# A change to a kernel

A Trainium2 kernel in Tile. Each change is traced through the code before it is run; then its result is given, and at the end why.

## The inputs

From the reference program:

~~~python
D_MODEL = 1024
BATCH = 1
SEQ = 256
DEPTH = 2
CONV_DIM = 512
CONV_WIDTH = 3
NSA_HEADS = 8
NSA_GROUPS = 2
HEADS_PER_GROUP = NSA_HEADS // NSA_GROUPS
HEAD_DIM = 64
ROT_DIM = HEAD_DIM // 4
ROPE_THETA = 500000.0
CMP_BLOCK = 32
CMP_STRIDE = 16
CMP_HIDDEN = 256
SLC_BLOCK = 64
N_SELECT = 16
WINDOW = 512
MEM_LEN = 256
MEM_HEADS = 4
MEM_HEAD_DIM = 128
D_FF = 2816
Q_BLOCK = 128
EPS = 1e-6
NEG = -1e30
BIG = 1e30
SPLIT_SIZES = (CONV_DIM, CONV_DIM, CONV_DIM, NSA_HEADS * HEAD_DIM, 6 * NSA_GROUPS * HEAD_DIM, 3 * NSA_HEADS, MEM_HEADS * MEM_HEAD_DIM, 3 * D_MODEL)
MIX_IN = 3 * CONV_DIM + NSA_HEADS * HEAD_DIM + 6 * NSA_GROUPS * HEAD_DIM + 3 * NSA_HEADS + MEM_HEADS * MEM_HEAD_DIM + 3 * D_MODEL
kernel_name = 'hybrid_conv_nsa_memory_macaron_block'
~~~

The reference program's inputs, by name, type and shape:

~~~text
x: float32 [1, 256, 1024]
mem: float32 [1, 256, 1024]
positions: int32 [1, 256]
ffn1_norm_pre: float32 [2, 1024]
ffn1_norm_post: float32 [2, 1024]
ffn1_w_in: float32 [2, 1024, 5632]
ffn1_w_out: float32 [2, 2816, 1024]
mix_norm_pre: float32 [2, 1024]
mix_norm_post: float32 [2, 1024]
mem_norm: float32 [2, 1024]
w_mix_in: float32 [2, 1024, 6424]
conv_w: float32 [2, 3, 512]
cmp_pos_k: float32 [2, 32, 64]
cmp_pos_v: float32 [2, 32, 64]
cmp_k_w1: float32 [2, 2048, 256]
cmp_k_b1: float32 [2, 256]
cmp_k_w2: float32 [2, 256, 64]
cmp_v_w1: float32 [2, 2048, 256]
cmp_v_b1: float32 [2, 256]
cmp_v_w2: float32 [2, 256, 64]
w_mem_kv: float32 [2, 1024, 1024]
w_branch_conv: float32 [2, 512, 1024]
w_branch_nsa: float32 [2, 512, 1024]
w_branch_mem: float32 [2, 512, 1024]
w_mix_out: float32 [2, 1024, 1024]
ffn2_norm_pre: float32 [2, 1024]
ffn2_norm_post: float32 [2, 1024]
ffn2_w_in: float32 [2, 1024, 5632]
ffn2_w_out: float32 [2, 2816, 1024]
~~~

## The kernel

This version passes the check below. Parts that the changes do not touch are left out, as marked.

~~~python
import math
from contextlib import ExitStack
import concourse.bass as bass
import concourse.tile as tile
from concourse import mybir
from concourse._compat import with_exitstack
from concourse.masks import make_identity
import concourse._compat as _compat
def _warn_once_fixed(msg, *args, **kwargs):
    kwargs.pop("level", None)
    pass
_compat.warn_once_per_call_stack = _warn_once_fixed
_compat.log.warn_once_per_call_stack = _warn_once_fixed
try:
    import concourse.bass as _b
    _b.log.warn_once_per_call_stack = _warn_once_fixed
except Exception:
    pass
F32 = mybir.dt.float32
F32R = mybir.dt.float32r
I32 = mybir.dt.int32
AF = mybir.ActivationFunctionType
OP = mybir.AluOpType
AX = mybir.AxisListType
P = 128
D = 1024
DEPTH = 2
DFF = 2816
EPS = 1e-6
NEG = -1e30
LEAD = 4
AHEAD = 4
LOADS = 7
WBUFS = 8
MBUFS = 7
ORDER = 0, 2, 1
ATT_0 = 6
STEPS = 1
START = 2
TAIL = 3
WARM = 7, 2, 2
FIRST = 2
FRONT = True
GAINS = 2
RAWBUFS = 4
GBUFS = 19
TBUFS = 8
ABUFS = 6
LANES = 4
NORM_B, NORM_C = 1, 1
AWAY, BACK, SPLIT = 1, 4, 12
DBUFS = 8
CMP = 4
ATT_A, ATT_B, ATT_C, ATT_D, ATT_T = 1, 3, 2, 5, 10
CHAINS = 3, 5
STAGED = 8
PACE, PACED = 9, ("nsa", "memory")
PRE = ("ffn1_norm_pre", "mix_norm_pre", "ffn2_norm_pre", "mem_norm")
INV_FREQ = [float.fromhex(v) for v in (
    "0x1.0p+0", "0x1.8d275ep-3", "0x1.341190p-5", "0x1.ddee9cp-8",
    "0x1.72ba44p-10", "0x1.1f91f0p-12", "0x1.be2188p-15", "0x1.5a0f4ep-17")]
def _pieces(value, bits, count):
    out = []
    for _ in range(count):
        e = math.floor(math.log2(abs(value)))
        q = 2.0 ** (e - bits + 1)
        piece = math.floor(value / q) * q
        out.append(piece)
        value -= piece
        if value == 0.0:
            break
    return out
class Nothing:
    def __getattr__(self, name):
        return self
    def __call__(self, *args, **kwargs):
        return self
    def __getitem__(self, key):
        return self
    def __iter__(self):
        return iter((1, 1))
def view(ap, off, dims):
    if isinstance(ap, Nothing):
        return ap
    return bass.AP(tensor=ap.tensor, offset=ap.offset + off, ap=[list(ap.ap[0])] + [list(d) for d in dims])
def f32(ap):
    return ap.bitcast(F32)
def trunk_kernel(tc: tile.TileContext, a, out: bass.AP):
    with ExitStack() as ctx:
        def pool(name, bufs, **kw):
            return ctx.enter_context(tc.tile_pool(name=name, bufs=bufs, **kw))
# ... lines 92 to 101 left out
def program(nc, pools, a, out, plan):
# ... lines 103 to 105 left out
    class Small:
        @staticmethod
        def tile(shape, dt, name, bufs=None):
            n = 1
            for d in shape[1:]:
                n *= d
            if bufs is not None:
                return sp_pool.tile(shape, dt, name=name, bufs=bufs)
            if n <= 8:
                return sp_pool.tile(shape, dt, name=name, tag="n", bufs=24)
            return sp_pool.tile(shape, dt, name=name, tag="m", bufs=MBUFS)
    sp = Small
    def bank(name):
        return psa.tile([P, 512], F32, name=name, tag="a")
    def tbank():
        return pst.tile([P, 512], F32, name="pt", tag="t")
    def gtile(name, dt=F32):
        return gp.tile([P, 1024], dt, name=name, tag="g")
    def ttile(name, dt=F32):
        return tp.tile([P, 520], dt, name=name, tag="tmp")
    x = [consts.tile([P, D], F32, name=f"x{t}") for t in range(2)]
    idle = ttile("idle", F32R)
    nc.vector.memset(f32(idle[:, :512]), 0.0)
    def keep_clock(count):
        ps = bank("idle")
        for _ in range(count):
            nc.tensor.matmul(ps, lhsT=idle[:, :P], rhs=idle[:, :512], start=True, stop=True)
    if WARM[0]:
        keep_clock(WARM[0])
    first = consts.tile([16, P], F32, name="first")
    nc.scalar.dma_start(first, a[PRE[0]].rearrange("l (k p) -> (l k) p", p=P))
    for half in range(2):
        sl = slice(half * 512, (half + 1) * 512)
        nc.sync.dma_start(x[0][:, sl], a["x"][0, 0:P, sl])
    ident = consts.tile([P, P], F32, name="ident")
    if not dry:
        make_identity(nc, ident)
    ident_r = consts.tile([P, P], F32R, name="ident_r")
    nc.vector.tensor_copy(ident_r, ident)
    mhalf = consts.tile([P, 1], F32, name="mhalf")
    nc.gpsimd.memset(mhalf, -0.5)
    gT = consts.tile([P, 64], F32, name="gT")
    gt_ps = tbank()
    nc.tensor.transpose(gt_ps[:, :16], first, ident[0:16, 0:16])
    nc.vector.tensor_copy(gT[:, 0:16], gt_ps[:, :16])
    def other_gains():
        rest = ttile("rest")
        for i in range(3):
            nc.gpsimd.dma_start(rest[i * 16:(i + 1) * 16, 0:P], a[PRE[i + 1]].rearrange("l (k p) -> (l k) p", p=P))
        def turn():
            pt = tbank()
            nc.tensor.transpose(pt[:, :48], rest[0:48, 0:P], ident[0:48, 0:48])
            nc.vector.tensor_copy(gT[:, 16:64], pt[:, :48])
        later(STAGED, turn)
    now = [0]
    order, found, ready = [], {}, {}
    free = {"raw": RAWBUFS, "w": WBUFS, "g": GAINS}
    loads, splits = [], []
    deferred = []
    serial = [0]
    def ask(kind, key, parts=None):
        if dry:
            if key not in found:
                found[key] = [now[0], kind, key, parts, 0]
                order.append(found[key])
            found[key][4] += 1
            return nc if kind == "g" else [nc, nc]
        if key not in ready:
            fetch(key)
        return ready[key]
    def unit(key, parts):
        hi, lo = ask("w", key, parts)
        later(0, lambda: drop("w", key))
        return hi, lo
    def drop(kind, key):
        if not dry:
            left[key] -= 1
            if left[key] == 0:
                free[kind] += 1
    def gain(name, l, t):
        return ask("g", (name, l, t))
    def load(item):
        _, kind, key, parts, _ = item
        if kind == "g":
            free["g"] -= 1
            g = gbp.tile([P, D], F32, name="gB")
            nc.sync.dma_start(g, a[key[0]][key[1]].partition_broadcast(P))
            ready[key] = g
            return
        free["raw"] -= 1
        raw = rawp.tile([P, 1024], F32, name="raw")
        segments = []
        for off, step, name, l, k0, nk, c0, n, gains in parts:
            dims = [[step, nk], [1, n]] if nk > 1 else [[1, n]]
            if name == "w_branch_nsa":
                for g in range(2):
                    src = a[name][l, g * 256 + k0 * 64:g * 256 + (k0 + nk) * 64, c0:c0 + n]
                    if nk > 1:
                        src = src.rearrange("(i d) n -> d i n", d=64)
                    nc.sync.dma_start(view(raw[g * 64:(g + 1) * 64], off, dims), src)
            elif step < 0:
                dims = [[n, 2], [1, n]]
                src = a[name][l, k0 * P:(k0 + 1) * P, :].rearrange("p (h c) -> p h c", h=2)[:, :, c0:c0 + n]
                nc.sync.dma_start(view(raw, off, dims), src)
                segments.append([off + n, n, None if gains is None else gain_col(gains, l, k0)])
            else:
                src = a[name][l, k0 * P:(k0 + nk) * P, c0:c0 + n]
                if nk > 1:
                    src = src.rearrange("(k p) n -> p k n", p=P)
                nc.sync.dma_start(view(raw, off, dims), src)
            for i in range(nk):
                segments.append([off + i * step, n, None if gains is None else gain_col(gains, l, k0 + i)])
        segments.sort(key=lambda v: v[0])
        merged = []
        for seg in segments:
            if merged and merged[-1][2] == seg[2] and merged[-1][0] + merged[-1][1] == seg[0]:
                merged[-1][1] += seg[1]
            else:
                merged.append(seg)
        splits.append((item, raw, merged))
    def split_unit():
        item, raw, segments = splits.pop(0)
        free["w"] -= 1
        hi = wp.tile([P, 1024], F32R, name="whi")
        lo = wp.tile([P, 1024], F32R, name="wlo")
        for off, n, col in segments:
            h, w, v = hi[:, off:off + n], lo[:, off:off + n], raw[:, off:off + n]
            if col is None:
                nc.scalar.copy(h, v)
                nc.vector.tensor_sub(w, v, f32(h))
            else:
                g = gT[:, col:col + 1]
                nc.scalar.activation(h, v, AF.Copy, scale=g)
                nc.vector.scalar_tensor_tensor(w, v, g, f32(h), op0=OP.mult, op1=OP.subtract)
        ready[item[2]] = [hi, lo]
        free["raw"] += 1
    def gain_col(name, l, k):
        return PRE.index(name) * 16 + l * 8 + k
    def prefetch():
        if dry:
            return
        while splits and splits[0][0][0] <= now[0] + AHEAD and free["w"] > 0:
            split_unit()
        if now[0] == 0 and not prologue:
            prologue.append(True)
            for _ in range(FIRST):
                load(loads.pop(0))
            nc.sync.dma_start(x[1], a["x"][0, P:2 * P, :])
        room = {"raw": True, "g": True}
        for item in list(loads):
            if item[0] > now[0] + LOADS or not any(room.values()):
                break
            kind = "g" if item[1] == "g" else "raw"
            room[kind] = room[kind] and free[kind] > 0
            if room[kind]:
                load(item)
                loads.remove(item)
    def fetch(key):
        while key not in ready:
            if splits and (splits[0][0][2] == key or free["raw"] == 0):
                split_unit()
            else:
                item = loads.pop(0)
                if item[1] == "g" and item[2] != key:
                    raise RuntimeError(f"no room for {key} before {item[2]}")
                load(item)
                if item[1] != "g":
                    continue
    def advance():
        now[0] += 1
        for item in sorted([d for d in deferred if d[0] <= now[0]], key=lambda d: d[:2]):
            deferred.remove(item)
            item[2]()
        prefetch()
    def later(delay, fn):
        serial[0] += 1
        deferred.append((now[0] + delay, serial[0], fn))
    prologue = []
    left = {}
    if not dry:
        loads.extend(plan)
        left.update({item[2]: item[4] for item in plan})
    def mm3(ps, xh, xl, wh, wl, start, stop, skip=False):
        nc.tensor.matmul(ps, lhsT=xh, rhs=wh, start=start, stop=False, skip_group_check=skip)
        nc.tensor.matmul(ps, lhsT=xh, rhs=wl, start=False, stop=False, skip_group_check=skip)
        nc.tensor.matmul(ps, lhsT=xl, rhs=wh, start=False, stop=stop, skip_group_check=skip)
    def product(hT, name, l, cols, gains):
        ps = [bank("acc") for _ in cols]
        for k in range(8):
            parts = [(0, -1, name, l, k, 1, cols[0][0], cols[0][1], gains)]
            hi, lo = unit((name, l, cols[0][0], k), parts)
            off = 0
            for (_, n), p in zip(cols, ps):
                mm3(p[:, :n], hT[0][:, k], hT[1][:, k], hi[:, off:off + n], lo[:, off:off + n], k == 0, k == 7)
                off += n
            yield 0
        return ps
    def product2(ps, x2, hi, lo, n, k0, first, last):
        for kk in range(2):
            k = k0 + kk
            mm3(ps[:, :n], x2[0][:, k], x2[1][:, k], hi[:, kk * n:(kk + 1) * n], lo[:, kk * n:(kk + 1) * n],
                first and kk == 0, last and kk == 1)
    def halves(hT, name, l, parts, gains):
        ps = bank("acc")
        width = sum(n for _, n in parts)
        for u in range(4):
            hi, lo = unit((name, l, parts[0][0], u), [(i * n, width, name, l, 2 * u, 2, c, n, gains)
                                                      for i, (c, n) in enumerate(parts)])
            product2(ps, hT, hi, lo, width, 2 * u, u == 0, u == 3)
            yield 0
        return ps
    def evac_split(hi, lo, ps, scale=None):
        if scale is None:
            nc.scalar.copy(hi, ps)
            nc.vector.tensor_sub(lo, ps, f32(hi))
        else:
            nc.scalar.activation(hi, ps, AF.Copy, scale=scale)
            nc.vector.scalar_tensor_tensor(lo, ps, scale, f32(hi), op0=OP.mult, op1=OP.subtract)
    def transpose4(src, c0, n=4):
        pt = tbank()
        for j in range(n):
            nc.tensor.transpose(pt[:, j * P:(j + 1) * P], src[:, c0 + j * P:c0 + (j + 1) * P], ident)
        return pt
    def turn(src, n, finish, wait):
        c, f = n // P, n // 4
        make = gtile if n > 512 else ttile
        blocks = make("blocks")
        nc.vector.transpose(blocks[:, :n], view(src, 0, [[32, 4], [P, c], [1, 32]]))
        there = dram.tile([P, 1024], F32, name="there", tag="d")
        def away():
            for q in range(4):
                nc.gpsimd.dma_start(there[:, q * f:(q + 1) * f].rearrange("(p j) f -> j p f", j=32),
                                    blocks[q * 32:(q + 1) * 32, :n].rearrange("j (p f) -> j p f", p=4))
        moved = []
        def back():
            moved.append(make("moved"))
            nc.gpsimd.dma_start(moved[0][:, :n], there[:, :n])
        later(AWAY, away)
        later(BACK, back)
        later(wait, lambda: finish(view(moved[0], 0, [[32, c], [f, 4], [1, 32]])))
    def quarters(ap, c):
        return ap if dry else ap.rearrange("p (c q i) -> p c q i", c=c, q=4)
    def turn_beside(src, n, put, wait=SPLIT):
        def split(mv):
            hi, lo = gtile("turnhi", F32R), gtile("turnlo", F32R)
            hv, lv = quarters(hi[:, :n], n // P), quarters(lo[:, :n], n // P)
            nc.scalar.copy(hv, mv)
            nc.vector.tensor_sub(lv, mv, f32(hv))
            put(hi, lo)
        turn(src, n, split, wait)
    def rstd(halves):
        ss = sp.tile([P, 2], F32, name="ss2")
        for i in range(2):
            junk = ttile("junk")
            nc.scalar.activation(junk[:, :512], halves[i], AF.Square, accum_out=ss[:, i:i + 1])
        v = sp.tile([P, 1], F32, name="nv")
        nc.vector.scalar_tensor_tensor(v, ss[:, 0:1], D * EPS, ss[:, 1:2], op0=OP.add, op1=OP.add)
        r = sp.tile([P, 1], F32, name="nr")
        nc.gpsimd.tensor_tensor(r, v, mhalf, op=OP.pow)
        return r
    def transpose_split(h, scale, hi, lo, half):
        pt = transpose4(h, half * 512)
        evac_split(hi[:, half * 512:(half + 1) * 512], lo[:, half * 512:(half + 1) * 512], pt, scale)
    def tokens_last(hi, lo):
        r = "p (k t) -> p k t"
        return hi.rearrange(r, k=8), lo.rearrange(r, k=8)
    def prenorm(src, warm=False):
        hi, lo = gtile("hThi", F32R), gtile("hTlo", F32R)
        for half in range(2):
            transpose_split(src, None, hi, lo, half)
            if warm and WARM[1 + half]:
                keep_clock(WARM[1 + half])
        r = rstd([src[:, 0:512], src[:, 512:1024]])
        rs = sp.tile([P, 4], F32, name="rs", bufs=6)
        nc.gpsimd.tensor_scalar(rs[:, 0:1], r, 32.0, None, op0=OP.mult)
        nc.gpsimd.tensor_scalar(rs[:, 1:2], r, 16.0, None, op0=OP.mult)
        nc.gpsimd.tensor_tensor(rs[:, 2:3], rs[:, 0:1], rs[:, 1:2], op=OP.mult)
        nc.gpsimd.tensor_scalar(rs[:, 3:4], r, 4.0, None, op0=OP.mult)
        yield NORM_B
        return tokens_last(hi, lo), [rs[:, i:i + 1] for i in range(4)]
    def postnorm(y, t, key, factor, last=False):
        g = gain(*key)
        r = rstd(y)
        tmp = [ttile(f"pn{i}") for i in range(2)]
        for i in range(2):
            sl = slice(i * 512, (i + 1) * 512)
# ... lines 392 to 400 left out
    def output(y, name, l, count, lhs, between=None):
        steps = [[(k, 0), (k, 1)] for k in range(count)]
        if TAIL:
            steps[-TAIL:] = [[(k, 0)] for k in range(count - TAIL, count)]
            steps[-1] += [(k, 1) for k in range(count - TAIL, count)]
        for n, step in enumerate(steps):
            if between is not None:
                between(n)
            for k, i in step:
                hi, lo = unit((name, l, k), [(0, 0, name, l, k, 1, 0, 1024, None)])
                sl = slice(i * 512, (i + 1) * 512)
                xh, xl = lhs(k)
                mm3(y[i], xh, xl, hi[:, sl], lo[:, sl], k == 0, k == count - 1)
            yield 0
    def ffn(t, l, which):
        w_in, w_out = f"ffn{which}_w_in", f"ffn{which}_w_out"
        hT, (_, r_half, r2_half, _) = yield from prenorm(x[t], t == 0 and l == 0 and which == 1)
        gT, wide = [None] * 3, [None]
        def gate(j, n, pa, pb):
            th = ttile("th")
            nc.scalar.activation(th[:, :n], pa[:, :n], AF.Tanh, scale=r_half)
            nc.vector.scalar_tensor_tensor(th[:, :n], th[:, :n], 1.0, pa[:, :n], op0=OP.add, op1=OP.mult)
            if j % 2 == 0:
                wide[0] = gtile("wide")
            both, c0 = wide[0], j % 2 * 512
            nc.vector.scalar_tensor_tensor(both[:, c0:c0 + n], th[:, :n], r2_half, pb[:, :n], op0=OP.mult, op1=OP.mult)
            if j % 2 == 1:
                turn_beside(both, c0 + n, lambda hi, lo: gT.__setitem__(j // 2, (hi, lo)))
        pre = f"ffn{which}_norm_pre"
        for j in range(5):
            pa, pb = yield from product(hT, w_in, l, [(j * 512, 512), (DFF + j * 512, 512)], pre)
            gate(j, 512, pa, pb)
        ps = yield from halves(hT, w_in, l, [(2560, 256), (DFF + 2560, 256)], pre)
        gate(5, 256, ps[:, 0:256], ps[:, 256:512])
        y = [bank("y0"), bank("y1")]
        def between(k):
            if k == 4 and t == 0 and which == 1:
                begin_layer(l)
        def lhs(k):
            c = (k % 8) * P
            return [v[:, c:c + P] for v in gT[k // 8]]
        yield from output(y, w_out, l, 22, lhs, between)
        yield from postnorm(y, t, (f"ffn{which}_norm_post", l, t), 0.5, which == 2 and l == DEPTH - 1)
    dmask = consts.tile([P, P], F32, name="dmask")
    cmadd = consts.tile([P, 2, 16], F32, name="cmadd")
    cm01 = consts.tile([P, 2, 16], F32, name="cm01")
    bmask = consts.tile([P, 8], F32, name="bmask")
    gmask = consts.tile([P, 2], F32, name="gmask")
    cosT = consts.tile([P, 2, 8], F32, name="cosT")
    sinT = consts.tile([P, 2, 8], F32, name="sinT")
    smallT = consts.tile([P, 96], F32, name="smallT")
    vz = [consts.tile([P, 1024], F32R, name=f"vz{t}") for t in range(2)]
    def setup():
        other_gains()
        nc.gpsimd.memset(dmask, 0.0)
        nc.gpsimd.affine_select(dmask, dmask, pattern=[[-1, P]], compare_op=OP.is_ge, fill=NEG,
                                base=0, channel_multiplier=1)
        nc.gpsimd.memset(cmadd, 0.0)
        nc.gpsimd.memset(cm01, 1.0)
        for t in range(2):
# ... lines 461 to 469 left out
        nc.vector.tensor_reduce(gmask, view(bmask, 0, [[1, 2], [2, 4]]), axis=AX.X, op=OP.add)
        for t in range(2):
            nc.gpsimd.memset(f32(vz[t]), 0.0)
        posi = consts.tile([P, 2], I32, name="posi")
        nc.gpsimd.dma_start(posi, a["positions"].rearrange("o (t p) -> p (o t)", p=P))
        posf = consts.tile([P, 2], F32, name="posf")
        nc.vector.tensor_copy(posf, posi)
        freq = consts.tile([P, 8], F32, name="freq")
        for j, v in enumerate(INV_FREQ):
            nc.gpsimd.memset(freq[:, j:j + 1], v)
        ang = consts.tile([P, 16], F32, name="ang")
        for t in range(2):
            nc.vector.tensor_scalar(ang[:, t * 8:(t + 1) * 8], freq, posf[:, t:t + 1], None, op0=OP.mult)
        kk = consts.tile([P, 16], F32, name="kk")
        kh = consts.tile([P, 16], F32, name="kh")
# ... lines 485 to 494 left out
        lim = 3.1415925
        nc.vector.tensor_scalar(ang, ang, lim, -lim, op0=OP.min, op1=OP.max)
        nc.scalar.activation(sinT.rearrange("p t j -> p (t j)"), ang, AF.Sin)
        nc.scalar.activation(kk, ang, AF.Sin, scale=0.5)
        nc.vector.tensor_mul(kk, kk, kk)
        nc.vector.tensor_scalar(cosT.rearrange("p t j -> p (t j)"), kk, -2.0, 1.0, op0=OP.mult, op1=OP.add)
        stage = ttile("stage")
        for l in range(DEPTH):
            b = l * 48
# ... lines 504 to 508 left out
        def turn():
            pt = tbank()
            nc.tensor.transpose(pt[:, :96], stage[0:96, 0:P], ident[0:96, 0:96])
            nc.vector.tensor_copy(smallT, pt[:, :96])
        later(STAGED, turn)
    shared = {}
    def begin_layer(l):
        if l == 0:
            setup()
        S = shared[l] = {"ymem": None, "ynsa": [None] * 2, "o": [None] * 2, "parts": [0, 0],
                         "om": [None] * 2, "mparts": 0, "KC": None,
                         "kd": [None] * 2, "gt": [None] * 2, "QT": [None] * 2, "qm": [None] * 2}
        add(("mem", l), memory(l))
    def memory(l):
        S = shared[l]
        H = []
        for mt in range(2):
            m = gtile("m")
            nc.sync.dma_start(m, a["mem"][0, mt * P:(mt + 1) * P, :])
            yield 3
            H.append((yield from prenorm(m)))
        yield 6
        ps = [bank("acc") for _ in range(2)]
        def products(c0):
            for u in range(4):
                hi, lo = unit(("w_mem_kv", l, c0, u), [(0, 512, "w_mem_kv", l, 2 * u, 2, c0, 512, "mem_norm")])
                for mt in range(2):
                    product2(ps[mt], H[mt][0], hi, lo, 512, 2 * u, u == 0, u == 3)
                yield 1
        yield from products(0)
        ks = [ttile("ks") for _ in range(2)]
        for mt in range(2):
            nc.scalar.activation(ks[mt][:, :512], ps[mt], AF.Copy, scale=H[mt][1][0])
        yield 2
        ps = [bank("acc") for _ in range(2)]
# ... lines 544 to 546 left out
        for mt in range(2):
            pt = transpose4(ks[mt], 0)
            v = pt.rearrange("p (h m) -> p h m", h=4)
            evac_split(S["km"][0][:, :, mt * P:(mt + 1) * P], S["km"][1][:, :, mt * P:(mt + 1) * P], v)
        yield from products(512)
        S["vm"] = []
        for mt in range(2):
            vm = gtile("vm", F32R)
            evac_split(vm[:, 0:512], vm[:, 512:1024], ps[mt], H[mt][1][0])
            S["vm"].append(vm)
    def rope(src, n, t, write):
        A = sp.tile([P, n, 2, 8], F32, name=f"ra{n}")
        B = sp.tile([P, n, 2, 8], F32, name=f"rb{n}")
        c = view(cosT, t * 8, [[0, n], [0, 2], [1, 8]])
        s = view(sinT, t * 8, [[0, n], [0, 2], [1, 8]])
        nc.gpsimd.tensor_tensor(A, src, c, op=OP.mult)
        nc.gpsimd.tensor_tensor(B, src, s, op=OP.mult)
        write(A, B)
    def kv_first(t, l, ps, r):
        S = shared[l]
        if t == 0:
            S["G"] = [ttile(f"G{i}") for i in range(2)]
            S["KT"] = (gtile("KTh", F32R), gtile("KTl", F32R))
        kvs = ttile("kvs")
        v = kvs[:, 0:384].rearrange("p (x c) -> p x c", x=2)
        src = ps[:, 0:256].rearrange("p (x c) -> p x c", x=2)
        nc.scalar.activation(v[:, :, 0:128], src, AF.Copy, scale=r[0])
        nc.vector.tensor_scalar(v[:, :, 128:192], src[:, :, 0:64], r[0], None, op0=OP.mult)
        kd = ttile("kd")
        S["kd"][t] = kd
        dup_in(kd, 0, ps, 256, r)
        vpad(t, 0, ps, 384, r)
        def turn():
            pt = tbank()
            for i in range(2):
                nc.tensor.transpose(pt[:, i * 256:i * 256 + P], kvs[:, i * 192:i * 192 + 128], ident)
                nc.tensor.transpose(pt[:, i * 256 + P:i * 256 + 2 * P], kvs[:, i * 192 + 64:i * 192 + 192], ident)
            for i in range(2):
                G = S["G"][i]
                for half in range(2):
                    col = t * P + 1 - half
                    pr = slice(64 * half, 64 * half + 64)
                    for g in range(2):
                        which = g if half == 0 else 1 - g
                        eng = nc.scalar.copy
                        eng(G[pr, g * 260 + col:g * 260 + col + P],
                            pt[pr, i * 256 + which * P:i * 256 + (which + 1) * P])
        later(2, turn)
    def dup_in(kd, var, ps, c0, r):
        nc.scalar.activation(view(kd, var * 256, [[128, 2], [64, 2], [1, 64]]),
                             view(ps, c0, [[64, 2], [0, 2], [1, 64]]), AF.Copy, scale=r[0])
    def vpad(t, var, ps, c0, r):
        hi = view(vz[t], var * 512, [[192, 2], [1, 64]])
        lo = view(vz[t], var * 512 + 256, [[192, 2], [1, 64]])
        src = view(ps, c0, [[64, 2], [1, 64]])
        evac_split(hi, lo, src, r[0])
    def kv_second(t, l, ps, r):
        S = shared[l]
# ... lines 605 to 607 left out
        gt = sp.tile([P, 24], F32, name="gt", bufs=2)
# ... lines 609 to 611 left out
        def write(A, B):
            for half in range(2):
                dst = view(kd, half * 8, [[128, 4], [64, 2], [1, 8]])
                ia = view(A, half * 8, [[16, 4], [0, 2], [1, 8]])
                ib = view(B, (1 - half) * 8, [[16, 4], [0, 2], [1, 8]])
                nc.gpsimd.tensor_tensor(dst, ia, ib, op=OP.add if half else OP.subtract)
        rope(view(kd, 0, [[128, 4], [8, 2], [1, 8]]), 4, t, write)
        def turn():
            pt = transpose4(kd, 0).rearrange("p (v k) -> p v k", v=4)
            kth = S["KT"][0].rearrange("p (v k) -> p v k", v=4)
            ktl = S["KT"][1].rearrange("p (v k) -> p v k", v=4)
            evac_split(kth[:, :, t * P:(t + 1) * P], ktl[:, :, t * P:(t + 1) * P], pt)
        later(3, turn)
    def q_part(t, l, ps, r):
        S = shared[l]
# ... lines 627 to 629 left out
        qr = sp.tile([P, 8, 16], F32, name="qr")
        def write(A, B):
            nc.gpsimd.tensor_tensor(qr[:, :, 0:8], A[:, :, 0, :], B[:, :, 1, :], op=OP.subtract)
            nc.gpsimd.tensor_tensor(qr[:, :, 8:16], A[:, :, 1, :], B[:, :, 0, :], op=OP.add)
        rope(view(qs, 0, [[64, 8], [8, 2], [1, 8]]), 8, t, write)
        qe = gtile("qe", F32R)
        QT = [gtile("QT0", F32R), gtile("QT1", F32R)]
# ... lines 637 to 641 left out
            def go():
                for half in range(2):
                    pt = tbank()
                    for j in range(4):
                        c = half * 4 + j
                        nc.tensor.transpose(pt[:, j * P:(j + 1) * P].bitcast(F32R), qe[:, c * P:(c + 1) * P], ident_r)
                    dst = QT[i][:, half * 512:(half + 1) * 512]
                    nc.scalar.copy(dst, pt)
                if i == 0:
                    nc.scalar.copy(e[:, :, 0, 0:16], qr)
                    nc.vector.tensor_sub(e[:, :, 1, 0:16], qr, f32(e[:, :, 0, 0:16]))
# ... lines 653 to 655 left out
    def recip_gate(sums, n, gate):
        r = sp.tile([P, n], F32, name=f"rg{n}")
        nc.vector.tensor_scalar(r, sums, 1e-30, None, op0=OP.max)
        nc.vector.reciprocal(r, r)
        if gate is not None:
            nc.vector.tensor_mul(r, r, gate)
        return r
    def values(t, var, g):
        c = var * 512 + g * 128
        return vz[t][:, c:c + 128], vz[t][:, c + 256:c + 384]
    def softmax_part(s3, dg, sums, place):
        n = s3.shape[1] if not dry else 1
        nc.vector.tensor_tensor(dg, dg, view(dmask, 0, [[0, n], [1, P]]), op=OP.add)
        nm = sp.tile([P, n], F32, name=f"nm{n}")
        nc.vector.tensor_reduce(nm, s3, axis=AX.X, op=OP.max, negate=True)
        for i in range(n):
            dst, k = place(i)
            nc.scalar.activation(dst, s3[:, i], AF.Exp, bias=nm[:, i:i + 1], accum_out=sums[:, k:k + 1])
    def attend_values(t, l, parts):
        def put(hi, lo):
            def go():
                for n, (half, kt, var, g) in enumerate(parts):
                    ph, pl = [v[:, half * 512:(half + 1) * 512] for v in (hi, lo)]
                    c = var * 512 + g * 128
                    vh, vl = vz[kt][:, c:c + 128], vz[kt][:, c + 256:c + 384]
                    accumulate(t, l, 1 / len(parts), [(vh, ph), (vh, pl), (vl, ph)])
            later(ATT_D, go)
        return put
    def nsa_first(l, g):
        S = shared[l]
        QT = S["QT"][0][1]
        sums = sp.tile([P, 8], F32, name="sums")
# ... lines 688 to 697 left out
            def place(c):
                k = c % 2 * 4 + u * 2 + c // 2
                return p[:, k * P:(k + 1) * P], k
# ... lines 701 to 709 left out
    def nsa_second(l, var, g):
        S = shared[l]
        QT = S["QT"][1][1]
        KT = [k.rearrange("p (v k) -> p v k", v=4) for k in S["KT"]]
        sums = sp.tile([P, 4], F32, name="sums")
# ... lines 715 to 732 left out
    def accumulate(t, l, share, products):
        S = shared[l]
        first = S["o"][t] is None
        if first:
            S["o"][t] = bank("o")
        o = S["o"][t]
        S["parts"][t] += share
        closing = S["parts"][t] == CHAINS[t]
        for n, (st, mv) in enumerate(products):
            nc.tensor.matmul(o, lhsT=st, rhs=mv, start=(first and (n == 0)),
                             stop=(closing and n == len(products) - 1), skip_group_check=True)
        if closing:
            y = gtile("ynsa", F32R)
            evac_split(y[:, 0:512], y[:, 512:1024], o)
            S["ynsa"][t] = y
    def compress(l, i):
        S = shared[l]
        nm = "kv"[i]
        w2s = sp.tile([P, 2, 64], F32, name="w2s")
        nc.gpsimd.dma_start(w2s, a[f"cmp_{nm}_w2"][l].rearrange("(k p) d -> p k d", p=P))
        G = S["G"][i]
        base = l * 48
        F = ttile("F")
# ... lines 756 to 761 left out
        FHL = gtile("FHL", F32R)
        Fr = FHL.rearrange("p (m v n) -> p m v n", m=16, v=2)
        nc.scalar.copy(Fr[:, :, 0], Fv)
        nc.vector.tensor_sub(Fr[:, :, 1], Fv, f32(Fr[:, :, 0]))
        yield 2
        z = bank("z")
        w1 = f"cmp_{nm}_w1"
        for u in range(4):
            hi, lo = unit((w1, l, u), [(0, 256, w1, l, 4 * u, 4, 0, 256, None)])
            for mm in range(4):
                m = 4 * u + mm
                c = mm * 256
                nc.tensor.matmul(z[0:64, 0:256], lhsT=FHL[:, m * 64:(m + 1) * 64], rhs=hi[:, c:c + 256],
                                 start=(m == 0), stop=False, skip_group_check=True)
                nc.tensor.matmul(z[0:32, 0:256], lhsT=FHL[:, m * 64:m * 64 + 32], rhs=lo[:, c:c + 256],
                                 start=False, stop=(m == 15), skip_group_check=True)
            yield 1
        zc = ttile("zc")
        nc.scalar.copy(zc[0:64, 0:256], z[0:64, 0:256])
        yield 1
        zt = tbank()
# ... lines 783 to 785 left out
        zs = sp.tile([P, 2, 32], F32, name="zs")
# ... lines 787 to 790 left out
        u1 = sp.tile([P, 2, 32], F32, name="u1")
        nc.vector.tensor_mul(u1, zs, zs)
        nc.vector.tensor_scalar(u1, u1, 0.044715, 1.0, op0=OP.mult, op1=OP.add)
        nc.vector.tensor_mul(u1, u1, zs)
        nc.scalar.activation(u1, u1, AF.Tanh, scale=math.sqrt(2.0 / math.pi))
        nc.vector.tensor_scalar(u1, u1, 0.5, 0.5, op0=OP.mult, op1=OP.add)
        nc.vector.tensor_mul(u1, u1, zs)
        if i == 0:
            w2r = ttile("w2r", F32R)
            wh = w2r[:, 0:256].rearrange("p (k v d) -> p k v d", k=2, v=2)
            wl = w2r[:, 256:512].rearrange("p (k v d) -> p k v d", k=2, v=2)
            src = view(w2s, 0, [[64, 2], [0, 2], [1, 64]])
            nc.scalar.copy(wh, src)
            nc.vector.tensor_sub(wl, src, f32(wh))
            gh = sp.tile([P, 2, 32], F32R, name="gh")
            gl = sp.tile([P, 2, 32], F32R, name="gl")
# ... lines 807 to 813 left out
            kc = sp.tile([P, 2, 32], F32R, name="kc", bufs=1)
            evac_split(kc[:, :, 0:16], kc[:, :, 16:32], ps[:, 0:32].rearrange("p (g n) -> p g n", g=2))
            S["KC"] = kc
        else:
            wh = sp.tile([P, 2, 64], F32R, name="w2vh")
            wl = sp.tile([P, 2, 64], F32R, name="w2vl")
# ... lines 820 to 832 left out
            vs = sp.tile([P, 64], F32, name="vs")
            nc.scalar.copy(vs[0:96], ps[0:96, 0:64])
            vf = sp.tile([P, 64], F32R, name="vf")
            nc.scalar.copy(vf[0:96], vs[0:96])
            vlo = sp.tile([P, 64], F32, name="vlo")
            nc.vector.tensor_sub(vlo[64:96], vs[64:96], f32(vf[64:96]))
            vst = sp.tile([P, 128], F32R, name="vst", bufs=1)
# ... lines 840 to 846 left out
    def cmp_attention(t, l):
        S = shared[l]
        QT = S["QT"][t][0]
# ... lines 850 to 855 left out
        sc = sp.tile([P, 8, 16], F32, name="sc")
        nc.vector.tensor_tensor(sc, s4[:, :, 1], view(cmadd, t * 16, [[0, 8], [1, 16]]), op=OP.add)
        nc.vector.tensor_tensor(sc, sc, s4[:, :, 0], op=OP.add)
        nm = sp.tile([P, 8], F32, name="nmc")
        nc.vector.tensor_reduce(nm, sc, axis=AX.X, op=OP.max, negate=True)
        nc.vector.tensor_tensor(sc, sc, view(nm, 0, [[1, 8], [0, 16]]), op=OP.add)
        nc.scalar.activation(sc, sc, AF.Exp)
        nc.vector.tensor_tensor(sc, sc, view(cm01, t * 16, [[0, 8], [1, 16]]), op=OP.mult)
        sm = sp.tile([P, 8], F32, name="smc")
# ... lines 865 to 871 left out
        pt = tbank()
# ... lines 873 to 879 left out
    def mem_query(t, l, ps, r):
        S = shared[l]
        qs = ttile("qms")
        nc.scalar.activation(qs[:, :512], ps, AF.Copy, scale=r[0])
        def turn():
            pt = transpose4(qs, 0)
            qT = gtile("qmT", F32R)
            evac_split(qT[:, 0:512], qT[:, 512:1024], pt)
            S["qm"][t] = qT
            if t == 1:
                S["ymT"] = [gtile("ymemh", F32R), gtile("ymeml", F32R)]
                for u in range(2):
                    add(("memory", l), mem_attention(l, u), True)
        later(2, turn)
    def mem_attention(l, u):
        S = shared[l]
        kmh, kml = S["km"]
        scale = 128.0 ** -0.5
        p = gtile("pm")
        sums = sp.tile([P, 4], F32, name="sumsm")
        for t in range(2):
# ... lines 901 to 908 left out
            nm = sp.tile([P, 2], F32, name="nmm")
# ... lines 910 to 916 left out
        r = sp.tile([P, 4], F32, name="rm")
# ... lines 918 to 943 left out
    def conv_part(t, l, u_s, c_ps, r):
        S = shared[l]
# ... lines 946 to 948 left out
        def turn():
            pt = transpose4(v, 0)
            vT = tp.tile([P, 4, 130], F32, name="vT", tag="tmp")
            if t == 0:
                nc.gpsimd.memset(vT[:, :, 0:2], 0.0)
                S["carry"] = sp.tile([P, 4, 2], F32, name="carry", bufs=1)
            else:
                nc.gpsimd.tensor_copy(vT[:, :, 0:2], S["carry"])
            nc.scalar.copy(vT[:, :, 2:130], pt.rearrange("p (c s) -> p c s", c=4))
            if t == 0:
                nc.gpsimd.tensor_copy(S["carry"], vT[:, :, 128:130])
            base = l * 48 + 32
            for c in range(4):
# ... lines 962 to 965 left out
                nc.vector.scalar_tensor_tensor(dst, vT[:, c, 0:128], w[0], dst, op0=OP.mult, op1=OP.add)
        later(2, turn)
        return cT
    def conv_out(cT, b_ps, r, put):
        bs = ttile("bs")
        nc.scalar.activation(bs[:, :512], b_ps, AF.Copy, scale=r[0])
        def turn():
            pt = transpose4(bs, 0)
            nc.vector.tensor_tensor(cT[:, :512], cT[:, :512], pt, op=OP.mult)
            y = gtile("yconv", F32R)
            nc.scalar.copy(y[:, 0:512], cT[:, :512])
            nc.vector.tensor_sub(y[:, 512:1024], cT[:, :512], f32(y[:, 0:512]))
            put(y)
        later(2, turn)
    def branch(yT, name, l, n0):
        ps = bank("br")
        for u in range(2):
            hi, lo = unit((name, l, n0, u), [(0, 512, name, l, 2 * u, 2, n0, 512, None)])
            product2(ps, yT, hi, lo, 512, 2 * u, u == 0, u == 1)
            yield 0
        return ps
    pending, lanes, counts, paced = [], [], {}, [0]
    def add(key, task, front=False):
        counts[key] = counts.get(key, 0) + 1
        if front and FRONT:
            n = sum(1 for k, _ in pending if k[0] == key[0])
            pending.insert(n, (key, task))
        else:
            pending.append((key, task))
    def background():
        while pending and len(lanes) < LANES and (pending[0][0][0] not in PACED or now[0] >= paced[0]):
            key, task = pending.pop(0)
            if key[0] in PACED:
                paced[0] = now[0] + PACE
            lanes.append([now[0], key, task])
        for lane in lanes:
            if lane[0] <= now[0]:
# ... lines 1003 to 1007 left out
                return True
        return False
    def done(key):
        return counts.get(key, 0) == 0
    def mixer(t, l):
        S = shared[l]
        hT, r = yield from prenorm(x[t])
        pre = "mix_norm_pre"
        def columns(c0, n=512):
            return halves(hT, "w_mix_in", l, [(c0, n)], pre)
        ps = yield from columns(2048)
        kv_first(t, l, ps, r)
        ps = yield from columns(2560, 280)
        kv_second(t, l, ps, r)
        def squeeze():
            for i in range(2):
                add(("cmp", l), compress(l, i))
        if t == 1:
            later(1, squeeze)
        ps = yield from columns(1536)
        q_part(t, l, ps, r)
        def attend():
            for g in range(2):
                if t == 0:
                    add(("nsa", l, t), nsa_first(l, g))
                else:
                    for var in range(2):
                        add(("nsa", l, t), nsa_second(l, var, g))
        later(ATT_0, attend)
        ps = yield from columns(2840)
        mem_query(t, l, ps, r)
        ps = yield from columns(0)
        u_s = ttile("us")
        nc.scalar.activation(u_s[:, :512], ps, AF.Copy, scale=r[0])
        ps = yield from columns(1024)
        cT = conv_part(t, l, u_s, ps, r)
        ps = yield from columns(512)
        made = []
        conv_out(cT, ps, r, made.append)
        merged = gtile("merged")
        for b in ORDER:
            name = ("w_branch_conv", "w_branch_nsa", "w_branch_mem")[b]
            for n in range(2):
                pg = yield from columns(3352 + b * 1024 + n * 512)
                th = ttile("gth")
                nc.scalar.activation(th[:, :512], pg, AF.Tanh, scale=r[1])
                if b == 2:
                    yield ("until", lambda: S["ymem"] is not None)
                    yT = [v.rearrange("p (k s) -> p k s", k=4)[:, :, t * P:(t + 1) * P] for v in S["ymT"]]
                else:
                    if b == 1:
                        yield ("until", lambda: S["ynsa"][t] is not None)
                    both = (made[0] if b == 0 else S["ynsa"][t]).rearrange("p (v k s) -> p v k s", v=2, k=4)
                    yT = (both[:, 0], both[:, 1])
                pb = yield from branch(yT, name, l, n * 512)
                dst = merged[:, n * 512:(n + 1) * 512]
                if b == ORDER[0]:
                    nc.vector.scalar_tensor_tensor(dst, th[:, :512], 1.0, pb, op0=OP.add, op1=OP.mult)
                else:
                    nc.vector.scalar_tensor_tensor(th[:, :512], th[:, :512], 1.0, pb, op0=OP.add, op1=OP.mult)
                    nc.vector.tensor_add(dst, dst, th[:, :512])
        yield NORM_C
        mh, ml = gtile("mThi", F32R), gtile("mTlo", F32R)
        for half in range(2):
            transpose_split(merged, 0.5, mh, ml, half)
        mT = tokens_last(mh, ml)
        yield NORM_B
        y = [bank("y0"), bank("y1")]
        yield from output(y, "w_mix_out", l, 8, lambda k: (mT[0][:, k], mT[1][:, k]))
        yield from postnorm(y, t, ("mix_norm_post", l, t), 1.0)
    def stream(t):
        for l in range(DEPTH):
            yield from ffn(t, l, 1)
            yield from mixer(t, l)
            yield from ffn(t, l, 2)
    streams = [stream(0), stream(1)]
    resume, blocked, steps, live = [0, START], [None, None], [0, 0], [True, True]
    prefetch()
    while any(live):
        for t in range(2):
            if blocked[t] is not None and blocked[t]():
                blocked[t] = None
        able = [t for t in range(2) if live[t] and blocked[t] is None and resume[t] <= now[0]]
        if not able or (able == [0] and live[1] and steps[0] - steps[1] >= LEAD):
            background()
            advance()
            continue
        if len(able) == 2:
            t = 0 if steps[0] - steps[1] < LEAD else 1
        else:
            t = able[0]
        try:
            got = next(streams[t])
        except StopIteration:
            live[t] = False
            continue
        if isinstance(got, tuple):
            blocked[t] = got[1]
        elif got:
            resume[t] = now[0] + got
        else:
            steps[t] += 1
            for _ in range(STEPS):
# ... lines 1111 to 1113 left out
_INS = ['x', 'mem', 'positions', 'ffn1_norm_pre', 'ffn1_norm_post', 'ffn1_w_in', 'ffn1_w_out',
        'mix_norm_pre', 'mix_norm_post', 'mem_norm', 'w_mix_in', 'conv_w',
        'cmp_pos_k', 'cmp_pos_v', 'cmp_k_w1', 'cmp_k_b1', 'cmp_k_w2', 'cmp_v_w1', 'cmp_v_b1', 'cmp_v_w2',
        'w_mem_kv', 'w_branch_conv', 'w_branch_nsa', 'w_branch_mem', 'w_mix_out',
        'ffn2_norm_pre', 'ffn2_norm_post', 'ffn2_w_in', 'ffn2_w_out']
def kernel(**inputs):
# ... lines 1120 to 1126 left out
    for name in _INS:
        v = _np.ascontiguousarray(inputs[name])
        arrays[f"in_{name}_dram"] = v
        args[name] = nc.dram_tensor(f"in_{name}_dram", v.shape, _mybir.dt.from_np(v.dtype),
                                    kind="ExternalInput").ap()
    o = nc.dram_tensor("out_0_dram", (1, 256, 1024), F32, kind="ExternalOutput").ap()
# ... lines 1133 to 1137 left out
~~~

## The check

Each version is built for the chip and then run in the instruction-level simulator with its race detector on. The run must end, and the outputs must be finite and agree with the reference within bounds. A version can fail by a data race, a semaphore race, a deadlock, NaN or inf, wrong values, a read of memory that it has not written, or a refusal by the build. The simulator fills memory that was never written with NaN and refuses most reads of bytes that still belong to an earlier tile. Tile gives a tile its slot at its first write; tiles of one tag take their slots in the order in which the code first writes them, while other ready work may be reordered; a deadlock over slots is found when the kernel is built. The race detector takes semaphore waits and drains, with what follows from them, as order. Queue order serves between TensorE's matmuls and transposes, except in the row-tile case below; on another engine it does not order a compute instruction's write after an earlier compute instruction's read, whatever the distance. It also counts as data races, when nothing orders them, two engines on one PSUM bank and 32-partition quadrant, reads included; two matmuls from different row tiles of one tiling mode into one bank and quadrant; and two Pool instructions in which different Q7 cores both read or both write the same 16 partitions, the cores being counted from each operand's start partition. A wait on an engine's compute instruction covers its earlier compute instructions. Most reads of SBUF or PSUM bytes last written under another tensor's name are refused, padding included.

## Change 1, to the kernel above

~~~diff
--- before.py
+++ after.py
@@ -194,8 +194,8 @@
             return
         free["raw"] -= 1
         raw = rawp.tile([P, 1024], F32, name="raw")
-        segments = []
-        for off, step, name, l, k0, nk, c0, n, gains in parts:
+        width = 0
+        for off, step, name, l, k0, nk, c0, n in parts:
             dims = [[step, nk], [1, n]] if nk > 1 else [[1, n]]
             if name == "w_branch_nsa":
                 for g in range(2):
@@ -207,40 +207,23 @@
                 dims = [[n, 2], [1, n]]
                 src = a[name][l, k0 * P:(k0 + 1) * P, :].rearrange("p (h c) -> p h c", h=2)[:, :, c0:c0 + n]
                 nc.sync.dma_start(view(raw, off, dims), src)
-                segments.append([off + n, n, None if gains is None else gain_col(gains, l, k0)])
+                width = max(width, off + 2 * n)
             else:
                 src = a[name][l, k0 * P:(k0 + nk) * P, c0:c0 + n]
                 if nk > 1:
                     src = src.rearrange("(k p) n -> p k n", p=P)
                 nc.sync.dma_start(view(raw, off, dims), src)
-            for i in range(nk):
-                segments.append([off + i * step, n, None if gains is None else gain_col(gains, l, k0 + i)])
-        segments.sort(key=lambda v: v[0])
-        merged = []
-        for seg in segments:
-            if merged and merged[-1][2] == seg[2] and merged[-1][0] + merged[-1][1] == seg[0]:
-                merged[-1][1] += seg[1]
-            else:
-                merged.append(seg)
-        splits.append((item, raw, merged))
+            width = max(width, off + (nk - 1) * step + n)
+        splits.append((item, raw, width))
     def split_unit():
-        item, raw, segments = splits.pop(0)
+        item, raw, n = splits.pop(0)
         free["w"] -= 1
         hi = wp.tile([P, 1024], F32R, name="whi")
         lo = wp.tile([P, 1024], F32R, name="wlo")
-        for off, n, col in segments:
-            h, w, v = hi[:, off:off + n], lo[:, off:off + n], raw[:, off:off + n]
-            if col is None:
-                nc.scalar.copy(h, v)
-                nc.vector.tensor_sub(w, v, f32(h))
-            else:
-                g = gT[:, col:col + 1]
-                nc.scalar.activation(h, v, AF.Copy, scale=g)
-                nc.vector.scalar_tensor_tensor(w, v, g, f32(h), op0=OP.mult, op1=OP.subtract)
+        nc.scalar.copy(hi[:, :n], raw[:, :n])
+        nc.vector.tensor_sub(lo[:, :n], raw[:, :n], f32(hi[:, :n]))
         ready[item[2]] = [hi, lo]
         free["raw"] += 1
-    def gain_col(name, l, k):
-        return PRE.index(name) * 16 + l * 8 + k
     def prefetch():
         if dry:
             return
@@ -289,10 +272,10 @@
         nc.tensor.matmul(ps, lhsT=xh, rhs=wh, start=start, stop=False, skip_group_check=skip)
         nc.tensor.matmul(ps, lhsT=xh, rhs=wl, start=False, stop=False, skip_group_check=skip)
         nc.tensor.matmul(ps, lhsT=xl, rhs=wh, start=False, stop=stop, skip_group_check=skip)
-    def product(hT, name, l, cols, gains):
+    def product(hT, name, l, cols):
         ps = [bank("acc") for _ in cols]
         for k in range(8):
-            parts = [(0, -1, name, l, k, 1, cols[0][0], cols[0][1], gains)]
+            parts = [(0, -1, name, l, k, 1, cols[0][0], cols[0][1])]
             hi, lo = unit((name, l, cols[0][0], k), parts)
             off = 0
             for (_, n), p in zip(cols, ps):
@@ -305,11 +288,11 @@
             k = k0 + kk
             mm3(ps[:, :n], x2[0][:, k], x2[1][:, k], hi[:, kk * n:(kk + 1) * n], lo[:, kk * n:(kk + 1) * n],
                 first and kk == 0, last and kk == 1)
-    def halves(hT, name, l, parts, gains):
+    def halves(hT, name, l, parts):
         ps = bank("acc")
         width = sum(n for _, n in parts)
         for u in range(4):
-            hi, lo = unit((name, l, parts[0][0], u), [(i * n, width, name, l, 2 * u, 2, c, n, gains)
+            hi, lo = unit((name, l, parts[0][0], u), [(i * n, width, name, l, 2 * u, 2, c, n)
                                                       for i, (c, n) in enumerate(parts)])
             product2(ps, hT, hi, lo, width, 2 * u, u == 0, u == 3)
             yield 0
@@ -363,16 +346,21 @@
         r = sp.tile([P, 1], F32, name="nr")
         nc.gpsimd.tensor_tensor(r, v, mhalf, op=OP.pow)
         return r
-    def transpose_split(h, scale, hi, lo, half):
+    def transpose_split(h, hi, lo, half, scale=None, gains=None):
         pt = transpose4(h, half * 512)
+        if gains is not None:
+            hf = ttile("hf")
+            nc.vector.tensor_tensor(view(hf, 0, [[P, 4], [1, P]]), view(pt, 0, [[P, 4], [1, P]]),
+                                    view(gT, gains + half * 4, [[1, 4], [0, P]]), op=OP.mult)
+            pt = hf[:, :512]
         evac_split(hi[:, half * 512:(half + 1) * 512], lo[:, half * 512:(half + 1) * 512], pt, scale)
     def tokens_last(hi, lo):
         r = "p (k t) -> p k t"
         return hi.rearrange(r, k=8), lo.rearrange(r, k=8)
-    def prenorm(src, warm=False):
+    def prenorm(src, name, l, warm=False):
         hi, lo = gtile("hThi", F32R), gtile("hTlo", F32R)
         for half in range(2):
-            transpose_split(src, None, hi, lo, half)
+            transpose_split(src, hi, lo, half, gains=PRE.index(name) * 16 + l * 8)
             if warm and WARM[1 + half]:
                 keep_clock(WARM[1 + half])
         r = rstd([src[:, 0:512], src[:, 512:1024]])
@@ -407,14 +395,14 @@
             if between is not None:
                 between(n)
             for k, i in step:
-                hi, lo = unit((name, l, k), [(0, 0, name, l, k, 1, 0, 1024, None)])
+                hi, lo = unit((name, l, k), [(0, 0, name, l, k, 1, 0, 1024)])
                 sl = slice(i * 512, (i + 1) * 512)
                 xh, xl = lhs(k)
                 mm3(y[i], xh, xl, hi[:, sl], lo[:, sl], k == 0, k == count - 1)
             yield 0
     def ffn(t, l, which):
         w_in, w_out = f"ffn{which}_w_in", f"ffn{which}_w_out"
-        hT, (_, r_half, r2_half, _) = yield from prenorm(x[t], t == 0 and l == 0 and which == 1)
+        hT, (_, r_half, r2_half, _) = yield from prenorm(x[t], f"ffn{which}_norm_pre", l, t == 0 and l == 0 and which == 1)
         gT, wide = [None] * 3, [None]
         def gate(j, n, pa, pb):
             th = ttile("th")
@@ -426,11 +414,10 @@
             nc.vector.scalar_tensor_tensor(both[:, c0:c0 + n], th[:, :n], r2_half, pb[:, :n], op0=OP.mult, op1=OP.mult)
             if j % 2 == 1:
                 turn_beside(both, c0 + n, lambda hi, lo: gT.__setitem__(j // 2, (hi, lo)))
-        pre = f"ffn{which}_norm_pre"
         for j in range(5):
-            pa, pb = yield from product(hT, w_in, l, [(j * 512, 512), (DFF + j * 512, 512)], pre)
+            pa, pb = yield from product(hT, w_in, l, [(j * 512, 512), (DFF + j * 512, 512)])
             gate(j, 512, pa, pb)
-        ps = yield from halves(hT, w_in, l, [(2560, 256), (DFF + 2560, 256)], pre)
+        ps = yield from halves(hT, w_in, l, [(2560, 256), (DFF + 2560, 256)])
         gate(5, 256, ps[:, 0:256], ps[:, 256:512])
         y = [bank("y0"), bank("y1")]
         def between(k):
@@ -451,7 +438,6 @@
     smallT = consts.tile([P, 96], F32, name="smallT")
     vz = [consts.tile([P, 1024], F32R, name=f"vz{t}") for t in range(2)]
     def setup():
-        other_gains()
         nc.gpsimd.memset(dmask, 0.0)
         nc.gpsimd.affine_select(dmask, dmask, pattern=[[-1, P]], compare_op=OP.is_ge, fill=NEG,
                                 base=0, channel_multiplier=1)
@@ -526,12 +512,12 @@
             m = gtile("m")
             nc.sync.dma_start(m, a["mem"][0, mt * P:(mt + 1) * P, :])
             yield 3
-            H.append((yield from prenorm(m)))
+            H.append((yield from prenorm(m, "mem_norm", l)))
         yield 6
         ps = [bank("acc") for _ in range(2)]
         def products(c0):
             for u in range(4):
-                hi, lo = unit(("w_mem_kv", l, c0, u), [(0, 512, "w_mem_kv", l, 2 * u, 2, c0, 512, "mem_norm")])
+                hi, lo = unit(("w_mem_kv", l, c0, u), [(0, 512, "w_mem_kv", l, 2 * u, 2, c0, 512)])
                 for mt in range(2):
                     product2(ps[mt], H[mt][0], hi, lo, 512, 2 * u, u == 0, u == 3)
                 yield 1
@@ -767,7 +753,7 @@
         z = bank("z")
         w1 = f"cmp_{nm}_w1"
         for u in range(4):
-            hi, lo = unit((w1, l, u), [(0, 256, w1, l, 4 * u, 4, 0, 256, None)])
+            hi, lo = unit((w1, l, u), [(0, 256, w1, l, 4 * u, 4, 0, 256)])
             for mm in range(4):
                 m = 4 * u + mm
                 c = mm * 256
@@ -980,7 +966,7 @@
     def branch(yT, name, l, n0):
         ps = bank("br")
         for u in range(2):
-            hi, lo = unit((name, l, n0, u), [(0, 512, name, l, 2 * u, 2, n0, 512, None)])
+            hi, lo = unit((name, l, n0, u), [(0, 512, name, l, 2 * u, 2, n0, 512)])
             product2(ps, yT, hi, lo, 512, 2 * u, u == 0, u == 1)
             yield 0
         return ps
@@ -1011,10 +997,9 @@
         return counts.get(key, 0) == 0
     def mixer(t, l):
         S = shared[l]
-        hT, r = yield from prenorm(x[t])
-        pre = "mix_norm_pre"
+        hT, r = yield from prenorm(x[t], "mix_norm_pre", l)
         def columns(c0, n=512):
-            return halves(hT, "w_mix_in", l, [(c0, n)], pre)
+            return halves(hT, "w_mix_in", l, [(c0, n)])
         ps = yield from columns(2048)
         kv_first(t, l, ps, r)
         ps = yield from columns(2560, 280)
@@ -1069,7 +1054,7 @@
         yield NORM_C
         mh, ml = gtile("mThi", F32R), gtile("mTlo", F32R)
         for half in range(2):
-            transpose_split(merged, 0.5, mh, ml, half)
+            transpose_split(merged, mh, ml, half, scale=0.5)
         mT = tokens_last(mh, ml)
         yield NORM_B
         y = [bank("y0"), bank("y1")]
@@ -1080,6 +1065,7 @@
             yield from ffn(t, l, 1)
             yield from mixer(t, l)
             yield from ffn(t, l, 2)
+    later(STAGED, other_gains)
     streams = [stream(0), stream(1)]
     resume, blocked, steps, live = [0, START], [None, None], [0, 0], [True, True]
     prefetch()
~~~

### Trace

1. The hunks, in the diff's order.
 - `load`: parts become 8-tuples; the segment list becomes one `width`; touches tag `raw`.
 - `split_unit`: one ACT copy and one DVE subtract over `[:, :n]` of `raw`, `whi`, `wlo`; `gain_col` goes.
 - `product`, `halves`, and later `output`, `memory`, `compress`, `branch`: the gains element leaves the tuples.
 - `transpose_split`: new argument order; a new `hf` tile (tag `tmp`, 8 slots) written by DVE from the PSUM bank `pt` times columns of `gT`.
 - `prenorm`: takes `name, l` and passes a column base of `gT`.
 - `ffn`, `mixer`, `memory`: pass the norm name; `pre` goes.
 - `setup`: no longer calls `other_gains`; `later(STAGED, other_gains)` is queued before the streams start.
 - `mixer`: the `merged` call names `scale=0.5`.

2. Does `width` equal the bytes loaded, with no hole? The part shapes by hand:
 - `product`: off 0, step -1, n 512. The branch sets 0 + 2*512 = 1024; the common line gives 0 + 0*(-1) + 512 = 512; the maximum is 1024. The DMA's `[[n, 2], [1, n]]` fills 0..1023.
 - `halves` with two 256s: step 512, nk 2. Offset 0 fills 0..255 and 512..767, offset 256 fills 256..511 and 768..1023; the width is 1024.
 - `columns(2560, 280)`: step 280, nk 2, so 0..559; the width is 560.
 - `output`: 1024. `cmp` w1: 3*256 + 256 = 1024. `branch`: 512 + 512 = 1024, and for `w_branch_nsa` the two g passes write partitions 0-63 and 64-127 with the same dims.
 Every byte of `raw[:, :n]` is written before `nc.scalar.copy(hi[:, :n], raw[:, :n])`. The readers `hi[:, kk * n:(kk + 1) * n]` stop at 560 in the 280 case and at 1024 elsewhere, so no unwritten weight is read.

3. Does a tuple of nine survive? The loop `for off, step, name, l, k0, nk, c0, n in parts` would raise on one. All printed `unit(` calls (`product`, `halves`, `output`, `memory`, `compress`, `branch`) carry eight: for example `(0, 256, w1, l, 4 * u, 4, 0, 256)`. Parts of `memory`, `compress` and others are not printed and are not guessed at. `splits` is read elsewhere only as `splits[0][0][0]` and `splits[0][0][2]`, the item, so its changed third member disturbs nothing.

4. Is the gain put on the right element? `transpose4(h, half * 512)` places block j, which is features (half*4+j)*128 + p, on partition p, columns j*128 to j*128+127, tokens along the free axis. The operand `view(gT, gains + half * 4, [[1, 4], [0, P]])` gives column gains + half*4 + j, repeated over 128 tokens. `first` is loaded as `"l (k p) -> (l k) p"` and transposed, so column l*8+k holds gain k*128+p. For `mem_norm`, l = 1, half 1, j = 3: 48 + 8 + 4 + 3 = 63, the last of 64 columns. For `ffn1_norm_pre`, l = 0, half 0, j = 0: column 0. `rest` rows i*16 + l*8 + k land at column 16 + i*16 + l*8 + k, matching index i+1.

5. Is the mathematics kept? Formerly the weight rows were scaled by the gain; now hT is. Contraction is over the feature, so the sum of h*g*w is the same. `rstd` still reads the unscaled `src`. Each norm's hT meets only weights that were scaled by that same norm's name: `w_in` with `ffn{which}_norm_pre`, `w_mix_in` with `mix_norm_pre`, `w_mem_kv` with `mem_norm`. `lo` is formed as `hf` minus `hi`, so the three-product split is as fine as before. Double gain is excluded because `split_unit` has no gain path left.

6. Which `gT` does `transpose_split` see? `ffn` has its own list `gT, wide = [None] * 3, [None]`, but that name is local to `ffn`. `transpose_split` is defined in `program` and resolves to the `consts` tile.

7. Are columns 16..63 written before their first read in code order? `later(STAGED, other_gains)` is queued at now 0 with 8, so it runs at now 8; its inner `later(STAGED, turn)` runs at 16. `advance` iterates over a sorted copy, so adding during it is safe. The first reader outside columns 0..15 is `memory`, added by `begin_layer` at `k == 4` of stream 0's ffn1 output, after 40 product yields and 4 `halves` yields. The main loop's tail after `for _ in range(STEPS)` is not printed; if it advances once per step, now is at least 44 there. Can now lag behind the steps? The unprinted tail cannot settle that alone, yet every load horizon (`now[0] + LOADS`) and the `later` in `unit` that releases weights depend on steps moving `now`: with `WBUFS = 8`, 40 units cannot pass without `advance` dropping them. Thus 16 is long past. The mixer's read comes later still. Columns 0..15 are copied before the streams exist.

8. Is the new DVE instruction legal? Inputs: `pt` in PSUM and `gT` in SBUF, output SBUF fp32. The Trainium skill's PSUM page allows VectorE one tensor input from PSUM, and there is exactly one. All start on partition 0, so quadrants agree. The pattern is partition plus two free dims, 4*128 = 512 of 520 columns. `view` with a zero step already appears on `cosT` and `dmask`. In the dry pass `view` returns the Nothing object, and `hf[:, :512]` does too.

9. Who orders the new accesses? `hf` is written by DVE, read by ACT (`nc.scalar.copy`) and by DVE; these are tile accesses for which Tile generates the semaphores. `pt` now has one reader instead of an ACT and a DVE reader, so bank sharing only shrinks. The moved `gT[:, 16:64]` write and the `hf` reads of `gT` go through the same tracking. The block removed from `split_unit` was ACT and DVE work on tiles, with no hand-written wait.

10. Can `hf` exhaust the 8 `tmp` slots? Each `hf` is last read within its own `transpose_split`, before anything later in code order needs a slot, so liveness rises by one at a time. `rstd` in the same `prenorm` already takes one `junk` on top of the same long-lived tiles (`G0`, `G1` and others); hence the peak there is unchanged. At the start: `idle`, hf, hf, junk, junk of stream 0; the last `idle` matmul follows `hf` half 1 directly. Five tiles by then, and stream 1's four more come after `idle` is done.

11. `rest` now lives from now 8 to 16. By the loop, stream 1's prenorm runs near now 5, and between 8 and 16 each stream makes about four product steps, giving one `th` or so. A cycle would need eight live tiles ahead of the transpose; two or three exist. `setup` in exchange holds one `tmp` tile fewer. The `merged` call passes `gains=None`, so it reads `pt` with scale 0.5 as before.

12. Weighing: no fault was found. The riskiest new access is the read of `gT` columns 48..63 by `memory`'s prenorm; it is closed by `later(STAGED, other_gains)` ending at now 16 against `if k == 4 and t == 0 and which == 1`. Remaining risk sits in the unprinted lines. The forecast is that the version passes.

Verdict before the run: it passes the check (chance of passing: 90 in 100).

### Result

The version passed the check.

## Why change 1 passed

A near version read memory that it had not written, or went out of bounds:

~~~text
RuntimeError: Attempt to read data for sbuf tensor gT_111 (id: 13) accessed memory that's uninitialized
~~~

From that version to this one:

~~~diff
--- before.py
+++ after.py
@@ -439,5 +439,4 @@
     vz = [consts.tile([P, 1024], F32R, name=f"vz{t}") for t in range(2)]
     def setup():
-        other_gains()
         nc.gpsimd.memset(dmask, 0.0)
         nc.gpsimd.affine_select(dmask, dmask, pattern=[[-1, P]], compare_op=OP.is_ge, fill=NEG,
@@ -1067,4 +1066,5 @@
             yield from mixer(t, l)
             yield from ffn(t, l, 2)
+    later(STAGED, other_gains)
     streams = [stream(0), stream(1)]
     resume, blocked, steps, live = [0, START], [None, None], [0, 0], [True, True]
~~~

The place where it could break is the time of the first read of `gT` columns 16 to 63. With the gain moved from `split_unit` into `transpose_split`, `memory` needs columns 48 to 55 (layer 0 of `mem_norm`) in its first `prenorm`, after one `yield 3`.

In the near version `setup` called `other_gains`, whose `later(STAGED, turn)` fills those columns 8 ticks later, while `setup` also precedes `add(("mem", l), memory(l))`. The read is therefore written in the code about 3 ticks after the task starts, ahead of the write. The simulator's "uninitialized" on `gT_111` fits; the message does not name the reader, so `memory` is the likely one.

Here `later(STAGED, other_gains)` is queued at tick 0, so the copy comes at 8 + 8 = 16. `begin_layer` comes at `k == 4`, after 40 + 4 + 4 = 48 yields of stream 0 that each count a step.

The original kernel had the late call too. There the gains were first needed by the `w_mem_kv` split, 3 + 1 + 3 + 1 + 6 = 14 ticks into `memory`, or 10 with `AHEAD` at 4, after the 8.

The rule comes from the code and the message: the write must stand in the code before the read, since tracking orders only accesses already traced.

On a chip. No chip run of this version is shown, and a pass in the simulator leaves that open.

The trace in hindsight. Step 7 decided it, by setting tick 16 against `begin_layer`. One supporting claim there is false: "40 units cannot pass without `advance` dropping them". `fetch` calls `split_unit` without testing `free["w"]`, so the counter does not hold units back; only `prefetch` tests it.

That step also rests on the left-out tail after `for _ in range(STEPS)`, and said so; the pass settles that `now` is far enough along. Steps 10 and 11 on `tmp` slots rested on partial counts beside left-out bodies; the build's success settles that no slot cycle arises. The column arithmetic in step 4 recounts correctly, 63 being the last of 64 columns.

To carry over. When a scale moves from the weights to the activations, find the new first reader of the scale table and compare its tick with that of the deferred copy that fills the table.
